# A change to a kernel

A Trainium2 kernel in raw Bass. Each change is traced through the code before it is run; then its result is given, and at the end why.

## The inputs

From the reference program:

~~~python
D_MODEL = 1024
BATCH = 1
SEQ = 2048
DEPTH = 1
CHUNK = 64
PLE_DIM = 256
CONV_DIM = 512
CONV_WIDTH = 31
N_HEADS = 8
N_KV_HEADS = 2
HEAD_DIM = 64
ATTN_DIM = N_HEADS * HEAD_DIM
KV_DIM = N_KV_HEADS * HEAD_DIM
GROUP = N_HEADS // N_KV_HEADS
WINDOW = 128
WINDOW_CHUNKS = WINDOW // CHUNK
ROPE_THETA = 10000.0
D_FF = 2816
FFN_CONV_WIDTH = 3
N_BRANCHES = 2
EPS = 1e-6
IN_DIM = 2 * CONV_DIM + ATTN_DIM + 2 * KV_DIM + N_BRANCHES * D_MODEL
kernel_name = "hybrid_conformer_swa_sink_gated_block"
_drawn_inputs = setup_inputs
def setup_inputs(seed: int = 0) -> dict:
    key = jax.random.key(seed)
    ks = jax.random.split(key, 24)
    L, D = DEPTH, D_MODEL
    gain = lambda k, n: 1.0 + _normal(k, (L, n), 0.05)
    return {
        "x": _normal(ks[0], (BATCH, SEQ, D), 1.0),
        "p": _normal(ks[1], (DEPTH, BATCH, SEQ, PLE_DIM), 1.0),
        "positions": (jnp.arange(SEQ, dtype=jnp.int32)[None, :]
                      + jax.random.randint(ks[2], (BATCH, 1), 0, 1024, dtype=jnp.int32)),
        "g_pre_mix": gain(ks[3], D),
        "w_in": _normal(ks[4], (L, D, IN_DIM), D ** -0.5),
        "conv_dw_w": _normal(ks[5], (L, CONV_WIDTH, CONV_DIM), CONV_WIDTH ** -0.5),
        "conv_dw_b": _normal(ks[6], (L, CONV_DIM), 0.02),
        "conv_ln_g": gain(ks[7], CONV_DIM),
        "conv_ln_b": _normal(ks[8], (L, CONV_DIM), 0.02),
        "w_conv_out": _normal(ks[9], (L, CONV_DIM, D), CONV_DIM ** -0.5),
        "attn_sinks": _normal(ks[10], (L, N_HEADS), 1.0),
        "w_attn_out": _normal(ks[11], (L, ATTN_DIM, D), ATTN_DIM ** -0.5),
        "w_out": _normal(ks[12], (L, D, D), D ** -0.5),
        "g_post_mix": gain(ks[13], D),
        "g_pre_ffn": gain(ks[14], D),
        "w_up": _normal(ks[15], (L, D, 2 * D_FF), D ** -0.5),
        "ffn_dw_w": _normal(ks[16], (L, FFN_CONV_WIDTH, D_FF), FFN_CONV_WIDTH ** -0.5),
        "ffn_dw_b": _normal(ks[17], (L, D_FF), 0.02),
        "w_down": _normal(ks[18], (L, D_FF, D), D_FF ** -0.5),
        "g_post_ffn": gain(ks[19], D),
        "w_ple": _normal(ks[20], (L, PLE_DIM, D), PLE_DIM ** -0.5),
        "w_ple_gate": _normal(ks[21], (L, D, D), D ** -0.5),
    }
def setup_inputs(seed=0):
    import zlib
    import numpy as np
    out = dict(_drawn_inputs(seed))
    spreads = {}
    factors = {'conv_ln_b': 3.695, 'attn_sinks': 8.0, 'ffn_dw_b': 5.066}
    for name, (base, spread) in spreads.items():
        noise = np.random.default_rng([zlib.crc32(name.encode()), seed]).standard_normal(out[name].shape)
        drawn = base * np.exp(spread * noise) if base else spread * noise
        out[name] = __import__('jax').numpy.asarray(drawn.astype(out[name].dtype))
    for name, factor in factors.items():
        out[name] = (out[name] * factor).astype(out[name].dtype)
    return out
~~~

## The kernel

This version passes the check below. Parts that the changes do not touch are left out, as marked.

~~~python
from contextlib import ExitStack
import numpy as np
import concourse.bass as bass
from concourse import mybir
F32 = mybir.dt.float32
F32R = mybir.dt.float32r
I32 = mybir.dt.int32
ALU = mybir.AluOpType
ACT = mybir.ActivationFunctionType
AX = mybir.AxisListType
ds = bass.ds
P = 128
D = 1024
SEQ = 2048
T = 512
CHUNKS = SEQ // T
TT = T // P
KD_ = D // P
CONV = 512
NC = CONV // P
TAPS = 31
HALO = TAPS - 1
EARLY = 15
LATE = TAPS - EARLY
TAPS_A, TAPS_B = 6, 10
HEADS = 8
HD = 64
PAIRS = HEADS // 2
CH = 64
SUB = T // CH
FF = 2816
NF = FF // P
F1 = 16
F2 = NF - F1
PLE = 256
NP = PLE // P
EPS = 1e-6
SCALE = HD ** -0.5
SLOTS = 3
B_GLU = 0
B_QKV = B_GLU + 2 * NC
B_GA = B_QKV + PAIRS + 2
B_MRG = B_GA + KD_
B_WO = B_MRG + 2 * KD_
# ... lines 45 to 48 left out
B_WP = B_DN2 + F2 * KD_ // 8
B_PG = B_WP + NP * KD_ // 8
NB = B_PG + KD_
assert NB == 122 and all(b % 2 == 0 for b in (B_QKV, B_GA, B_MRG, B_WO, B_UP1, B_DN1, B_UP2, B_DN2, B_WP, B_PG, NB))
COLS = {}
def _col(name, n):
    COLS[name] = sum(w for _, w in COLS.values()), n
# ... lines 56 to 59 left out
NCOL = sum(w for _, w in COLS.values())
N_X, N_LN, N_POST, N_PRE, N_PF = range(5)
NORMS = 5
Q_LN, Q_POST, Q_PRE, Q_PF = 0, NC, NC + KD_, NC + 2 * KD_
NQ = NC + 3 * KD_
TWO_PI = 2 * np.pi
# ... lines 66 to 68 left out
MAGIC = 1.5 * 2 ** 23
PI_IN = 3.1415925
def build_kernel(nc, x, p, positions, weights, columns, identity, split_weights, out):
    with ExitStack() as ctx:
        top = [(nc.sbuf_base + 63) // 64 * 64]
        def region(nbytes):
            at = top[0]
            top[0] += (nbytes + 63) // 64 * 64
            assert top[0] <= nc.sbuf_usable_end, top[0]
            return at
        def sb(name, shape, dt, at=None):
            n = 4 * int(np.prod(shape[1:]))
            return nc.alloc_sbuf_tensor_at(name, shape, dt, offset=region(n) if at is None else at)
        K = 1024
        w_hi = sb("w_hi", [P, SLOTS, 8, P], F32R)
        at = region(SLOTS * 4 * K)
        w_lo = sb("w_lo", [P, SLOTS, 8, P], F32R, at)
        w_stage = sb("w_stage", [P, SLOTS, 8, P], F32, at)
        at = region(64 * K)
        u_hi = sb("u_hi", [P, KD_, T], F32R, at)
        u_lo = sb("u_lo", [P, KD_, T], F32R, at + 16 * K)
# ... lines 90 to 96 left out
        at = region(16 * K)
# ... lines 98 to 100 left out
        at = region(4 * (NC * (HALO + T) + NC * T))
# ... lines 102 to 106 left out
        ffn_halo = sb("ffn_halo", [P, NF, 2], F32)
        k_dup = sb("k_dup", [P, 2, CH + T], F32)
        v_odd = sb("v_odd", [P, TT, P], F32)
        v_even = sb("v_even", [P, TT + 1, P], F32)
        at = region(22 * K)
        junk = sb("junk", [P, D], F32, at + 8 * K)
        u_tmp = sb("u_tmp", [P, 2, T], F32, at + 4 * K)
        qT = sb("qT", [P, PAIRS, T], F32, at)
        cos_t = sb("cos_t", [P, T], F32, at + 8 * K)
        sin_t = sb("sin_t", [P, T], F32, at + 10 * K)
        angle = sb("angle", [P, T], F32, at + 14 * K)
        turns = sb("turns", [P, T], F32, at + 16 * K)
        trig = sb("trig", [P, 2, T], F32, at + 18 * K)
        glu_sg = sb("glu_sg", [P, 2, T], F32, at + 12 * K)
        rope_a = sb("rope_a", [P, 2, T], F32, at + 12 * K)
        rope_b = sb("rope_b", [P, 2, T], F32, at + 16 * K)
        prob = sb("prob", [P, 2, PAIRS, P], F32, at + 8 * K)
        probT = sb("probT", [P, 2, PAIRS, P], F32, at + 12 * K)
        v_cur = sb("v_cur", [P, 2, 2, 2, HD], F32, at + 16 * K)
        q_diag = sb("q_diag", [P, 2, PAIRS, P], F32, at + 18 * K)
        silu_c = sb("silu_c", [P, 2, T], F32, at + 8 * K)
        gate_b = sb("gate_b", [P, 2, T], F32, at)
        part_a = sb("part_a", [P, 2, T], F32, at + 4 * K)
        part_b = sb("part_b", [P, 2, T], F32, at + 8 * K)
        y_tmp = sb("y_tmp", [P, 2, T], F32, at + 12 * K)
        h_tmp = sb("h_tmp", [P, 2, T], F32, at + 12 * K)
        g_in = sb("g_in", [P, 2, 2 + T], F32, at)
        g_conv = sb("g_conv", [P, 2, T], F32, at + 4 * K + 64)
        g_act = sb("g_act", [P, 2, T], F32, at + 8 * K + 64)
        f_val = sb("f_val", [P, 2, T], F32, at + 12 * K + 64)
        f_tmp = sb("f_tmp", [P, 2, T], F32, at + 16 * K + 64)
        ple_sg = sb("ple_sg", [P, 2, T], F32, at)
        ple_t = sb("ple_t", [P, 2, T], F32, at + 4 * K)
        pos_i = sb("pos_i", [P, T], I32)
        ssum = sb("ssum", [P, T], F32)
        sq = sb("sq", [P, 2, T], F32)
        diag = sb("diag", [P, TT, P], F32)
        r_ffn = sb("r_ffn", [P, T], F32)
        ident = sb("ident", [P, P], F32)
        ones = sb("ones", [P, P], F32)
        col = sb("col", [P, NCOL], F32)
        prev_bias = sb("prev_bias", [P, CH], F32)
        x_ss = sb("x_ss", [P, TT], F32)
        n_root = sb("n_root", [P, TT], F32)
        n_var = sb("n_var", [P, TT], F32)
        n_r = sb("n_r", [P, TT], F32)
# ... lines 153 to 160 left out
        ps = ctx.enter_context(nc.psum_tensor("ps", [P, 8, T], F32))
        SMALL, BC = 6, 7
        XT_BANK = 2
        QK_BANK = 2, 3, 0, 1, 4
        V_BANK = 5
        GA_BANK = 2
        SC = 0
        PV = 6
        GB_BANK, CV_BANK, AT_BANK = (0, 2), (1, 3), (4, 5)
        WO_BANK = 0, 2, 6, 7, 1, 3, 4, 5
        DN1_BANK = 4
        DN2_BANK = 4, 5, 0, 1
        PLE_BANK = 2, 3, 4, 5, 0, 1, 2, 3
        PG_BANK = 4, 5, 0, 1, 2, 3, 4, 5
        OT_BANK = 6, 7, 0, 1
        def column(name, i=0):
            first, n = COLS[name]
            return col[:, ds(first + i, 1)] if not isinstance(i, int) else col[:, first + i:first + i + 1]
        def column_range(name):
            first, n = COLS[name]
            return col[:, first:first + n]
        def four(ap):
            return ap.rearrange("p (t n) -> p t n", t=TT)
        def sem(name):
            return ctx.enter_context(nc.semaphore(name))
        const_loaded, x_loaded, pos_loaded, p_loaded, out_stored = map(
            sem, ("const_loaded", "x_loaded", "pos_loaded", "p_loaded", "out_stored"))
        w_loaded = [sem(f"w_loaded_{i}") for i in range(SLOTS)]
        w_stored = [sem(f"w_stored_{i}") for i in range(SLOTS)]
        setup = sem("setup")
        block_done = sem("block_done")
        w_hi_ready = sem("w_hi_ready")
        w_lo_ready = sem("w_lo_ready")
        x_squared = sem("x_squared")
        xt_done, h_loaded, ut_ready, u_hi_ready, u_ready = map(
            sem, ("xt_done", "h_loaded", "ut_ready", "u_hi_ready", "u_ready"))
        root_ready, norm_step, diag_ready, bc_ready = map(sem, ("root_ready", "norm_step", "diag_ready", "bc_ready"))
        sq_ready, ss_added, ss_zeroed, ssum_done = map(sem, ("sq_ready", "ss_added", "ss_zeroed", "ssum_done"))
        trig_step, trig_ready, trig_done = map(sem, ("trig_step", "trig_ready", "trig_done"))
        glu_sig, glu_done, halo_in, conv_tap = map(sem, ("glu_sig", "glu_done", "halo_in", "conv_tap"))
        rope_swapped, rope_step, rope_done, k_halo, v_step, v_ready = map(
            sem, ("rope_swapped", "rope_step", "rope_done", "k_halo", "v_step", "v_ready"))
        q_diag_ready, q_zeroed, v_cur_ready, qk_done, sm_step, sm_ready, exp_done, pn_ready, t_done, pt_ready, pv_done, \
            ao_hi, ao_lo, gate_a_ready = map(sem, (
                "q_diag_ready", "q_zeroed", "v_cur_ready", "qk_done", "sm_step", "sm_ready", "exp_done", "pn_ready", "t_done",
                "pt_ready", "pv_done", "ao_hi", "ao_lo", "gate_a_ready"))
        ln_summed, mean_ready, ln_centred, ln_scaled, silu_ready, c_hi, c_lo = map(
            sem, ("ln_summed", "mean_ready", "ln_centred", "ln_scaled", "silu_ready", "c_hi", "c_lo"))
        gate_b_ready, part_a_ready, merged, yt_ready, y_hi_ready, y_lo_ready, y2_out = map(
            sem, ("gate_b_ready", "part_a_ready", "merged", "yt_ready", "y_hi_ready", "y_lo_ready", "y2_out"))
        mid_step, h_mid, u2_hi, u2_lo, r_ffn_ready = map(sem, ("mid_step", "h_mid", "u2_hi", "u2_lo", "r_ffn_ready"))
        ffn_step, g_in_ready, tap0_ready, conv3_done, gelu_ready, val_read, ft_ready, f_hi_ready, f_lo_ready = map(
            sem, ("ffn_step", "g_in_ready", "tap0_ready", "conv3_done", "gelu_ready", "val_read", "ft_ready",
                  "f_hi_ready", "f_lo_ready"))
        d1_out, d2_acc, pt_done, p_hi, p_lo, ple_out = map(sem, ("d1_out", "d2_acc", "pt_done", "p_hi", "p_lo", "ple_out"))
        pn_step = sem("pn_step")
        h3_step, h3_mid, h3_hi, h3_lo, ple_sig, ple_mul, out_ready, ot_done, os_out = map(
            sem, ("h3_step", "h3_mid", "h3_hi", "h3_lo", "ple_sig", "ple_mul", "out_ready", "ot_done", "os_out"))
        SETUPS = 7
        block = ctx.enter_context(nc.Block())
        @block.sync
        def _(sp):
            sp.dma_start(col[:, :], columns).then_inc(const_loaded, 16)
            sp.dma_start(ident[:, :], identity).then_inc(const_loaded, 16)
            def load_x(token):
                sp.dma_start(x_rows[:, :, :], x[ds(token, T), :].rearrange("(t p) d -> p t d", p=P)).then_inc(x_loaded, 16)
            def load_positions(token):
                sp.dma_start(pos_i[:, :], positions[0:1, ds(token, T)].broadcast_to([P, T])).then_inc(pos_loaded, 16)
            load_x(0)
            load_positions(0)
            def load_block(b, c):
                n = c * NB + b
                slot = n % SLOTS
                if n >= SLOTS:
                    sp.wait_ge(block_done, n - SLOTS + 1)
                    if n - SLOTS < NB:
                        sp.wait_ge(w_stored[slot], (n // SLOTS) * 32)
                if c == 0:
                    sp.dma_start(w_stage[:, slot].rearrange("p k n -> p (k n)"), weights[b]).then_inc(w_loaded[slot], 16)
                else:
                    sp.dma_start(w_hi[:, slot].bitcast(F32).rearrange("p k n -> p (k n)"), split_weights[b, 0]).then_inc(w_loaded[slot], 16)
                    sp.dma_start(w_lo[:, slot].bitcast(F32).rearrange("p k n -> p (k n)"), split_weights[b, 1]).then_inc(w_loaded[slot], 16)
            def store_block(b):
                slot = b % SLOTS
                sp.wait_ge(w_lo_ready, b + 1)
                sp.dma_start(split_weights[b, 0], w_hi[:, slot].bitcast(F32).rearrange("p k n -> p (k n)")).then_inc(w_stored[slot], 16)
                sp.dma_start(split_weights[b, 1], w_lo[:, slot].bitcast(F32).rearrange("p k n -> p (k n)")).then_inc(w_stored[slot], 16)
            for c in range(CHUNKS):
                for b in range(NB):
                    if b == B_UP1:
                        sp.wait_ge(c_lo, c * NC + NC)
                        sp.dma_start(p_rows[:, :, :], p[ds(c * T, T), :].rearrange("(t p) d -> p t d", p=P)).then_inc(p_loaded, 16)
                        load_positions(((c + 1) & (CHUNKS - 1)) * T)
                    if c == 0 and b >= SLOTS - 1:
# ... lines 255 to 261 left out
        def _(pool):
            for b in range(NB):
                pool.wait_ge(w_hi_ready, b + 1)
                nc.gpsimd.tensor_tensor(w_lo[:, b % SLOTS], w_stage[:, b % SLOTS], w_hi[:, b % SLOTS].bitcast(F32),
                                        ALU.subtract).then_inc(w_lo_ready, 1)
        @block.scalar
        def _(act):
# ... lines 269 to 277 left out
            def x_square(c, t):
                if t == 0:
                    act.wait_ge(x_loaded, c * 16 + 16)
                copy(junk[:, :], x_rows[:, t], ACT.Square, accum_out=x_ss[:, t:t + 1]).then_inc(x_squared, 1)
                act.wait_ge(x_squared, c * TT + t + 1)
            def root(src, count):
                copy(n_root[:, :], src, ACT.Sqrt, bias=column("eps"), scale=1.0 / count).then_inc(root_ready, 1)
# ... lines 285 to 287 left out
            for c in range(0, CHUNKS):
                def split(half, par):
                    b = 2 * half + par
                    if c * NB + b >= 2:
                        act.wait_ge(block_done, c * NB + b - 1)
                    if c > 0 or b >= NB:
                        return
                    act.wait_ge(w_loaded[b % SLOTS], (b // SLOTS + 1) * 16)
                    copy(w_hi[:, b % SLOTS], w_stage[:, b % SLOTS], ACT.Copy).then_inc(w_hi_ready, 1)
                def split_block(b):
                    split(b // 2, b % 2)
                def done(b):
                    act.wait_ge(block_done, c * NB + b + 1)
                def square(q, src, slot):
                    act.wait_ge(ss_added, c * NQ + q + 1)
                    copy(sq[:, slot], src, ACT.Square).then_inc(sq_ready, 1)
                split(0, 0)
                split(0, 1)
                def u_tiles(i):
                    for n in range(2):
                        act.wait_ge(ut_ready, c * KD_ + 2 * i + (n + 1))
                        copy(u_hi[:, 2 * i + n], u_tmp[:, n], ACT.Copy).then_inc(u_hi_ready, 1)
                for i in range(0, 2):
                    u_tiles(i)
# ... lines 312 to 318 left out
                act.wait_ge(trig_ready, c * 2 + 2)
                copy(cos_t[:, :], trig[:, 1], ACT.Sin).then_inc(trig_done, 1)
                act.wait_ge(out_stored, c * (16 * KD_) + 16 * KD_)
                split_block(B_GLU + 5)
                for j in range(NC):
                    if j >= 2:
                        split(B_GLU // 2 + j + 1, 0)
                    done(B_GLU + max(2 * j + 1, 3))
                    act.wait_ge(glu_done, c * NC + j + 1)
                    copy(glu_sg[:, j % 2], ps[:, 2 * j + 1], ACT.Sigmoid).then_inc(glu_sig, 1)
                    if j >= 2:
                        split(B_GLU // 2 + j + 1, 1)
                for j in range(PAIRS + 1):
                    split_block(B_QKV + j + 2)
                    done(B_QKV + j)
                    if j == 0:
                        act.wait_ge(trig_done, c * 2 + 2)
                    if j >= 2:
                        act.wait_ge(rope_done, c * (PAIRS + 1) + j - 1)
                    for q in range(4):
                        last = copy(rope_b[32 * q:32 * q + 32, j % 2], ps[32 * (q ^ 1):32 * (q ^ 1) + 32, QK_BANK[j]],
                                    ACT.Copy)
                    last.then_inc(rope_swapped, 1)
                def attend_q(i):
                    for s in range(2):
                        now = ds(2 * CH * i + CH * s, CH)
                        copy(q_diag[0:CH, s, :, 0:CH], qT[0:CH, :, now], ACT.Copy)
                        copy(q_diag[CH:P, s, :, CH:P], qT[CH:P, :, now], ACT.Copy).then_inc(q_diag_ready, 1)
                act.wait_ge(rope_done, (c + 1) * (PAIRS + 1))
                act.wait_ge(q_zeroed, c + 1)
                attend_q(0)
                split_block(B_GA + 1)
                done(B_QKV + PAIRS + 1)
                v_new = four(ps[:, V_BANK])
                copy(v_even[CH:P, 0], v_even[CH:P, TT], ACT.Copy)
                copy(v_odd[:, :, :], v_new, ACT.Copy).then_inc(v_step, 1)
                act.wait_ge(v_step, c + 1)
                copy(v_even[0:CH, 0:TT], v_new[0:CH], ACT.Copy)
                copy(v_even[CH:P, 1:TT + 1], v_new[CH:P], ACT.Copy).then_inc(v_ready, 1)
                def attend_exp(i):
                    for s in range(2):
                        act.wait_ge(sm_ready, c * SUB + 2 * i + (s + 1))
                        for a in range(PAIRS):
                            copy(prob[:, s, a], ps[:, SC + s, P * a:P * a + P], ACT.Exp, bias=s_neg[:, s, a:a + 1],
                                 scale=SCALE, accum_out=s_den[:, s, a:a + 1])
                        copy(s_sinke[:, s], s_sink[:, s], ACT.Exp).then_inc(exp_done, 1)
                def attend(i, more):
                    for s, v in enumerate((v_even, v_odd)):
                        src = v[:, ds(i, 1)].rearrange("p o (g d) -> p (o g) d", g=2)
                        for twice in range(2):
                            last = copy(v_cur[:, s, :, twice], src, ACT.Copy)
                        last.then_inc(v_cur_ready, 1)
                    if more:
                        attend_q(i + 1)
                    split(B_GA // 2 + i + 1, 0)
                    split(B_GA // 2 + i + 1, 1)
                    for s in range(2):
                        act.wait_ge(t_done, c * SUB + 2 * i + (s + 1))
                        copy(probT[:, s], four(ps[:, PV + s]), ACT.Copy).then_inc(pt_ready, 1)
                    for s in range(2):
                        copy(gate_a[:, 2 * i + s], ps[:, GA_BANK + s], ACT.Sigmoid).then_inc(gate_a_ready, 1)
                    for s in range(2):
                        act.wait_ge(pv_done, c * SUB + 2 * i + (s + 1))
                        now = ds(2 * CH * i + CH * s, CH)
                        ao = four(ps[:, PV + s])
                        copy(ca_hi[0:CH, NC:, now], ao[0:CH, :, 0:CH], ACT.Copy)
                        copy(ca_hi[CH:P, NC:, now], ao[CH:P, :, CH:P], ACT.Copy).then_inc(ao_hi, 1)
                    if more:
                        attend_exp(i + 1)
                act.wait_ge(v_ready, c + 1)
                attend_exp(0)
                for i in range(0, SUB // 2 - 1):
                    attend(i, True)
                attend(SUB // 2 - 1, False)
                def gate_b_tile(i, n):
                    act.wait_ge(merged, c * KD_ + 2 * i + (n + 1))
                    copy(gate_b[:, n], ps[:, GB_BANK[n]], ACT.Sigmoid).then_inc(gate_b_ready, 1)
                def centred_square(j):
                    act.wait_ge(ln_centred, c * NC + j + 1)
                    square(Q_LN + j, conv_acc[:, j], j % 2)
# ... lines 399 to 409 left out
                for j in range(NC):
# ... lines 411 to 414 left out
                    act.wait_ge(silu_ready, c * NC + j + 1)
                    copy(ca_hi[:, j], silu_c[:, j % 2], ACT.Copy).then_inc(c_hi, 1)
                    if j == 1:
                        split_block(B_MRG + 5)
                def merge_y(i):
                    for n in range(2):
                        act.wait_ge(yt_ready, c * KD_ + 2 * i + (n + 1))
                        copy(y_hi[:, 2 * i + n], y_tmp[:, n], ACT.Copy).then_inc(y_hi_ready, 1)
                split_block(B_MRG + 6)
                merge_y(0)
# ... lines 425 to 437 left out
                def out_projection(j):
                    done(B_WO + max(j, 3))
                    square(Q_POST + j, ps[:, WO_BANK[j]], j % 2)
                    copy(acc[:, j], ps[:, WO_BANK[j]], ACT.Copy).then_inc(y2_out, 1)
                for b in range(2, 6):
                    split_block(B_WO + b)
# ... lines 444 to 458 left out
                def mid_tiles(i):
                    for n in range(2):
                        act.wait_ge(ss_added, c * NQ + Q_PRE + 2 * i + (n + 1))
                        act.wait_ge(h_mid, c * KD_ + 2 * i + (n + 1))
                        copy(y_hi[:, 2 * i + n], h[:, 2 * i + n], ACT.Identity, bias=0.0,
                             scale=column("g_pre_ffn", 2 * i + n)).then_inc(u2_hi, 1)
                        copy(sq[:, n], h[:, 2 * i + n], ACT.Square).then_inc(sq_ready, 1)
# ... lines 466 to 474 left out
                act.wait_ge(bc_ready, c * NORMS + N_PRE + 1)
                copy(r_ffn[:, :], ps[:, BC], ACT.Copy).then_inc(r_ffn_ready, 1)
                split_block(B_UP1 + 5)
                def up(i, n, first_block, first_tile, splits=True):
# ... lines 479 to 488 left out
                    act.wait_ge(ft_ready, item)
                    copy(f_hi[:, 2 * i + (first_tile % F1 + n)], f_tmp[:, n], ACT.Copy).then_inc(f_hi_ready, 1)
                up(0, 0, B_UP1, 0, splits=False)
                split_block(B_UP1 + 6)
# ... lines 493 to 499 left out
                for i in range(0, KD_ // 2):
                    for n in range(2):
                        split(B_DN1 // 2 + 2 * i + (n + 1), 0)
                        split(B_DN1 // 2 + 2 * i + (n + 1), 1)
                        copy(acc[:, 2 * i + n], ps[:, DN1_BANK + n], ACT.Copy).then_inc(d1_out, 1)
                for k in range(NP):
                    act.wait_ge(pt_done, c * NP + k + 1)
                    copy(f_hi[:, F1 - NP + k], ps[:, PV + k], ACT.Copy).then_inc(p_hi, 1)
                for i in range(0, F2 // 2):
                    for n in range(2):
# ... lines 510 to 519 left out
                for j in range(6):
                    if j == 0:
                        split(B_WP // 2 + 1, 0)
                    done(B_WP + j // 4)
                    copy(ple[:, j], ps[:, PLE_BANK[j]], ACT.Copy).then_inc(ple_out, 1)
                def h3_tiles(i):
                    for n in range(2):
                        act.wait_ge(h3_mid, c * KD_ + 2 * i + (n + 1))
                        copy(y_hi[:, 2 * i + n], h[:, 2 * i + n], ACT.Copy).then_inc(h3_hi, 1)
                h3_tiles(0)
                split(B_PG // 2, 1)
# ... lines 531 to 535 left out
                for j in range(6, KD_):
                    copy(ple[:, j], ps[:, PLE_BANK[j]], ACT.Copy).then_inc(ple_out, 1)
                def ple_gate(j):
                    done(B_PG + max(j, 3))
                    act.wait_ge(out_ready, c * KD_ + j + 1)
                    copy(ple_sg[:, j % 2], ps[:, PG_BANK[j]], ACT.Sigmoid).then_inc(ple_sig, 1)
                def out_rows(f):
                    act.wait_ge(ot_done, c * KD_ + f + 1)
                    copy(ple[:, f], ps[:, OT_BANK[f % 4]], ACT.Copy).then_inc(os_out, 1)
                    act.wait_ge(os_out, c * KD_ + f + 5)
                    act.dma_start(out[ds(c * T, T), P * f:P * f + P].rearrange("(t p) d -> p t d", p=P),
                                  four(ple[:, f])).then_inc(out_stored, 16)
# ... lines 548 to 574 left out
        def _(pe):
            pe.wait_ge(const_loaded, 32)
            pe.wait_ge(setup, SETUPS)
            for c in range(0, CHUNKS):
                def ready(b):
                    if c == 0:
                        pe.wait_ge(w_lo_ready, b + 1)
                    else:
                        n = c * NB + b
                        slot = n % SLOTS
                        first = -(-(NB - slot) // SLOTS)
                        pe.wait_ge(w_loaded[slot], 16 * first + 32 * (n // SLOTS + 1 - first))
                def product(bank, b, kk, hi, lo, start, stop):
                    slot = (c * NB + b) % SLOTS
                    nc.tensor.matmul(bank, w_hi[:, slot, kk], hi, start=start, stop=False)
                    nc.tensor.matmul(bank, w_hi[:, slot, kk], lo, start=False, stop=False)
                    return nc.tensor.matmul(bank, w_lo[:, slot, kk], hi, start=False, stop=stop)
                def full_block(b, bank, hi, lo, between=None):
                    ready(b)
                    for k in range(8):
                        if k == 4 and between is not None:
                            between()
                        last = product(ps[:, bank], b, k, hi[:, k], lo[:, k], k == 0, k == 7)
                    last.then_inc(block_done, 1)
                def four_by_tile(b, banks, hi, lo, hi_there, lo_there):
                    for k in range(8):
# ... lines 601 to 611 left out
                        if k % 2 == 1:
                            last.then_inc(block_done, 1)
                def token_sums(n, q_end):
                    pe.wait_ge(ss_added, c * NQ + (q_end + 2))
                    for t in range(TT):
                        last = nc.tensor.matmul(ps[:, SMALL, t:t + 1], ssum[:, P * t:P * t + P], ones[:, 0:1],
                                                start=True, stop=True)
                    last.then_inc(ssum_done, 1)
                def spread(n):
                    pe.wait_ge(diag_ready, c * NORMS + (n + 1))
                    nc.tensor.matmul(ps[:, BC], ones[:, :], diag[:, :, :].rearrange("p t n -> p (t n)"),
                                     start=True, stop=True).then_inc(bc_ready, 1)
                pe.wait_ge(x_loaded, c * 16 + 16)
                pe.wait_ge(ple_sig, c * KD_ + 2)
                for f in range(KD_):
                    if f >= 4:
                        pe.wait_ge(h_loaded, c * KD_ + f - 3)
                    for t in range(TT):
                        last = nc.tensor.transpose(ps[:, XT_BANK + f % 4, P * t:P * t + P], x_rows[:, t, P * f:P * f + P], ident[:, :])
                    last.then_inc(xt_done, 1)
                pe.wait_ge(os_out, c * KD_ + 4)
                spread(N_X)
                pe.wait_ge(h_loaded, c * KD_ + KD_)
                four_by_tile(B_GLU, (0, 1, 2, 3), u_hi, u_lo, u_hi_ready, u_ready)
                for b in range(4, 8):
                    full_block(B_GLU + b, b, u_hi, u_lo)
                for j in range(PAIRS + 1):
                    glu_tile = QK_BANK[j] // 2
                    pe.wait_ge(glu_done, c * NC + (glu_tile + 3))
                    full_block(B_QKV + j, QK_BANK[j], u_hi, u_lo)
                ready(B_QKV + PAIRS + 1)
                v_slot = (c * NB + B_QKV + PAIRS + 1) % SLOTS
                for t in range(TT):
                    tok = slice(P * t, P * t + P)
                    for k in range(8):
                        nc.tensor.matmul(ps[:, V_BANK, tok], u_hi[:, k, tok], w_hi[:, v_slot, k], start=(k == 0), stop=False)
                        nc.tensor.matmul(ps[:, V_BANK, tok], u_lo[:, k, tok], w_hi[:, v_slot, k], start=False, stop=False)
                        last = nc.tensor.matmul(ps[:, V_BANK, tok], u_hi[:, k, tok], w_lo[:, v_slot, k], start=False, stop=(k == 7))
                last.then_inc(block_done, 1)
                pe.wait_ge(rope_done, c * (PAIRS + 1) + 4)
                def scores(i):
                    for s in range(2):
                        pe.wait_ge(q_diag_ready, c * SUB + 2 * i + (s + 1))
                        for a in range(PAIRS):
                            lhs = q_diag[:, s, a]
                            g = a // 2
                            if s == 0:
                                nc.tensor.matmul(ps[:, SC, P * a:P * a + CH], lhs, k_dup[:, g, ds(2 * CH * i + CH, CH)],
                                                 start=True, stop=True)
                                last = nc.tensor.matmul(ps[:, SC, P * a + CH:P * a + P], lhs, k_dup[:, g, ds(2 * CH * i, CH)],
                                                        start=True, stop=True)
                            else:
                                last = nc.tensor.matmul(ps[:, SC + 1, P * a:P * a + P], lhs,
                                                        k_dup[:, g, ds(2 * CH * i + CH, 2 * CH)], start=True, stop=True)
                        last.then_inc(qk_done, 1)
                def attend(i, more):
                    for n in range(2):
                        ready(B_GA + 2 * i + n)
                        pe.wait_ge(gate_a_ready, c * KD_ + 2 * i + (n + 1))
                        for k in range(8):
                            last = product(ps[:, GA_BANK + n], B_GA + 2 * i + n, k, u_hi[:, k], u_lo[:, k], k == 0, k == 7)
                        last.then_inc(block_done, 1)
                    for s in range(2):
                        pe.wait_ge(pn_ready, c * SUB + 2 * i + (s + 1))
                        pe.wait_ge(ao_lo, c * SUB + 2 * i + (s + 1))
                        for a in range(PAIRS):
                            last = nc.tensor.transpose(ps[:, PV + s, P * a:P * a + P], prob[:, s, a], ident[:, :])
                        last.then_inc(t_done, 1)
                    if more:
                        scores(i + 1)
                    for s in range(2):
                        pe.wait_ge(pt_ready, c * SUB + 2 * i + (s + 1))
                        pe.wait_ge(v_cur_ready, c * SUB + 2 * i + (s + 1))
                        for a in range(PAIRS):
                            last = nc.tensor.matmul(ps[:, PV + s, P * a:P * a + P],
                                                    v_cur[:, s, a // 2].rearrange("p t d -> p (t d)"), probT[:, s, a],
                                                    start=True, stop=True)
                        last.then_inc(pv_done, 1)
                scores(0)
                for i in range(0, SUB // 2 - 1):
                    attend(i, True)
                attend(SUB // 2 - 1, False)
                def attention_outs(i, b):
                    ready(b)
                    for n in range(2):
                        pe.wait_ge(merged, c * KD_ + 2 * i + (n + 1))
                        for k in range(NC):
                            last = product(ps[:, AT_BANK[n]], b, NC * n + k, ca_hi[:, NC + k], ca_lo[:, NC + k],
                                           k == 0, k == NC - 1)
                    last.then_inc(block_done, 1)
                def conv_outs(i, b):
                    ready(b)
                    pe.wait_ge(merged, c * KD_ + 2 * i + 2)
                    for k in range(NC):
                        pe.wait_ge(c_lo, c * NC + (k + 1))
                        for n in range(2):
                            last = product(ps[:, CV_BANK[n]], b, 2 * k + n, ca_hi[:, k], ca_lo[:, k], k == 0, k == NC - 1)
                    last.then_inc(block_done, 1)
                def conv_mean():
                    pe.wait_ge(ao_lo, c * SUB + (SUB + 2))
                    pe.wait_ge(ln_summed, c * (NC - 1) + NC - 1)
                    nc.tensor.matmul(ps[:, BC], ones[:, :], ssum[:, :], start=True, stop=True).then_inc(mean_ready, 1)
                full_block(B_MRG, GB_BANK[0], u_hi, u_lo)
                pe.wait_ge(gate_a_ready, c * KD_ + (KD_ + 2))
                full_block(B_MRG + 1, GB_BANK[1], u_hi, u_lo, between=conv_mean)
                attention_outs(0, B_MRG + 2)
                token_sums(N_LN, Q_LN + NC)
# ... lines 719 to 744 left out
                def up_pair(i, n, first_block, first_tile):
                    pe.wait_ge(val_read, c * NF + 2 * i + (first_tile + n + 1))
                    for half in range(2):
                        full_block(first_block + 4 * i + 2 * n + half, 2 * n + half, y_hi, y_lo)
# ... lines 749 to 752 left out
                for i in range(0, KD_ // 2):
                    for n in range(2):
                        pe.wait_ge(d1_out, c * KD_ + 2 * i + (n + 1))
                        for k in range(F1):
# ... lines 757 to 760 left out
                            if k % 8 == 7:
                                last.then_inc(block_done, 1)
                pe.wait_ge(p_loaded, c * 16 + 16)
                for k in range(NP):
# ... lines 765 to 771 left out
                for j in range(KD_):
# ... lines 773 to 776 left out
                    for k in range(F2):
# ... lines 778 to 783 left out
                        if q % 8 == 7:
                            last.then_inc(block_done, 1)
                def ple_out_tile(j):
                    if j == 0:
# ... lines 788 to 792 left out
                    for k in range(NP):
# ... lines 794 to 797 left out
                        if q % 8 == 7:
                            last.then_inc(block_done, 1)
                for j in range(6):
                    if j == 3:
# ... lines 802 to 806 left out
                def out_tile(f):
                    pe.wait_ge(out_ready, c * KD_ + f + 3)
                    if f >= 4:
                        pe.wait_ge(os_out, c * KD_ + f + 1)
                    for t in range(TT):
                        last = nc.tensor.transpose(ps[:, OT_BANK[f % 4], P * t:P * t + P], h[:, f, P * t:P * t + P],
                                                   ident[:, :])
                    last.then_inc(ot_done, 1)
# ... lines 815 to 830 left out
        def _(dve):
            V = nc.vector
# ... lines 833 to 862 left out
                def trig_link(ins):
                    step[0] += 1
                    ins.then_inc(trig_step, 1)
                    dve.wait_ge(trig_step, c * 14 + step[0])
# ... lines 867 to 879 left out
            for c in range(0, CHUNKS):
                def done(b):
                    dve.wait_ge(block_done, c * NB + b + 1)
                def zero_sum(which):
                    V.memset(ssum[:, :], 0.0).then_inc(ss_zeroed, 1)
                def add_square(q, slot, which):
                    dve.wait_ge(ss_zeroed, c * 4 + (which + 1))
                    dve.wait_ge(sq_ready, c * NQ + q + 1)
                    dve.wait_ge(ss_added, c * NQ + q + 2)
                    V.tensor_tensor(ssum[:, :], ssum[:, :], sq[:, slot], ALU.add).then_inc(ss_added, 1)
                def load_h(first, end):
                    for j in range(first, end):
                        dve.wait_ge(xt_done, c * KD_ + j + 1)
                        V.tensor_scalar(h[:, j], ps[:, XT_BANK + j % 4], 1.0, None, ALU.mult).then_inc(h_loaded, 1)
# ... lines 894 to 908 left out
                def tap(j, t, count, beside):
                    src = conv_in[:, j, ds(t, T)]
                    dst = conv_acc[:, j]
                    if isinstance(t, int) and t == 0:
                        V.tensor_scalar(dst, src, column("conv_w", j * TAPS), column("conv_b", j),
                                        ALU.mult, ALU.add).then_inc(conv_tap, 1)
                    else:
                        dve.wait_ge(conv_tap, c * (NC * TAPS) + (count - beside + 1))
                        V.scalar_tensor_tensor(dst, src, column("conv_w", t + j * TAPS), dst, ALU.mult,
                                               ALU.add).then_inc(conv_tap, 1)
                def early_taps(pair, first, end):
                    for t in range(first, end):
                        for n in range(2):
                            tap(2 * pair + n, t, 2 * (pair * EARLY + t) + n, 2)
                def glu(pair):
                    for j in (2 * pair, 2 * pair + 1):
                        dve.wait_ge(glu_sig, c * NC + j + 1)
                        V.tensor_tensor(conv_in[:, j, HALO:], ps[:, 2 * j], glu_sg[:, j % 2], ALU.mult).then_inc(glu_done, 1)
                    dve.wait_ge(glu_done, c * NC + 2 * pair + 4)
                dve.wait_ge(glu_sig, c * NC + 1)
                V.tensor_copy(conv_in[:, :, 0:HALO], conv_halo[:, :, :]).then_inc(halo_in, 1)
                dve.wait_ge(halo_in, c + 1)
                glu(0)
                early_taps(0, 0, EARLY)
                glu(1)
                V.tensor_copy(conv_halo[:, :, :], conv_in[:, :, T:])
                dve.wait_ge(trig_done, c * 2 + 2)
                V.tensor_copy(k_dup[:, :, 0:CH], k_dup[:, :, T:T + CH]).then_inc(k_halo, 1)
                dve.wait_ge(k_halo, c + 1)
                for j in range(PAIRS + 1):
                    early_taps(1, min(EARLY, 4 * j), min(EARLY, 4 * j + 4))
                    if j == PAIRS:
                        V.memset(q_diag[:, :, :, :], 0.0).then_inc(q_zeroed, 1)
                    at = (c * (PAIRS + 1) + j) * 2
                    done(B_QKV + j)
                    dve.wait_ge(rope_swapped, c * (PAIRS + 1) + j + 1)
                    V.tensor_tensor(rope_a[:, j % 2], ps[:, QK_BANK[j]], cos_t[:, :], ALU.mult).then_inc(rope_step, 1)
                    V.tensor_tensor(rope_b[:, j % 2], rope_b[:, j % 2], sin_t[:, :], ALU.mult).then_inc(rope_step, 1)
                    dve.wait_ge(rope_step, at + 2)
                    if j < PAIRS:
                        V.tensor_tensor(qT[:, j], rope_a[:, j % 2], rope_b[:, j % 2], ALU.add).then_inc(rope_done, 1)
                    else:
                        for g in range(2):
                            for to in range(2):
                                last = V.tensor_tensor(k_dup[CH * to:CH * to + CH, g, CH:], rope_a[CH * g:CH * g + CH, j % 2],
                                                       rope_b[CH * g:CH * g + CH, j % 2], ALU.add)
                        last.then_inc(rope_done, 1)
                    dve.wait_ge(rope_done, c * (PAIRS + 1) + j + 1)
                def score_maxima(i):
                    first = i == 0
                    step = [0 if first else 1]
                    def link(ins):
                        step[0] += 1
                        ins.then_inc(sm_step, 1)
                        dve.wait_ge(sm_step, c * (SUB // 2 * 4 + 1) + i * 4 + step[0])
                    for s in range(2):
                        scores = four(ps[:, SC + s])
                        dve.wait_ge(qk_done, c * SUB + 2 * i + (s + 1))
                        if s == 0 and first:
                            link(V.tensor_tensor(scores[:, :, CH:], scores[:, :, CH:],
                                                 prev_bias[:, :].unsqueeze(1).broadcast_to([P, PAIRS, CH]), ALU.add))
                            V.memset(prev_bias[:, :], 0.0)
                        link(V.tensor_reduce(s_max[:, s], scores, AX.X, ALU.max))
                        link(V.scalar_tensor_tensor(s_m[:, s], s_max[:, s], SCALE, column_range("sinks"), ALU.mult, ALU.max))
                        V.tensor_tensor(s_sink[:, s], column_range("sinks"), s_m[:, s], ALU.subtract)
                        V.tensor_scalar(s_neg[:, s], s_m[:, s], -1.0, None, ALU.mult).then_inc(sm_ready, 1)
                def attend(i, more):
                    step = [0]
                    def link(ins):
                        step[0] += 1
                        ins.then_inc(pn_step, 1)
                        dve.wait_ge(pn_step, c * (SUB // 2 * 4) + i * 4 + step[0])
                    def taps(first, end):
                        for n in range(first, end):
                            tap(n % NC, i * (LATE // NC) + (EARLY + n // NC), i * LATE + (NC * EARLY + n), NC)
                    for s in range(2):
                        dve.wait_ge(exp_done, c * SUB + 2 * i + (s + 1))
                        link(V.tensor_tensor(s_den[:, s], s_den[:, s], s_sinke[:, s], ALU.add))
                        link(V.reciprocal(s_rec[:, s], s_den[:, s]))
                        V.tensor_tensor(prob[:, s], prob[:, s], s_rec[:, s].unsqueeze(2).broadcast_to([P, PAIRS, P]),
                                        ALU.mult).then_inc(pn_ready, 1)
                    taps(0, TAPS_A if more else LATE)
                    if more:
                        score_maxima(i + 1)
                        taps(TAPS_A, TAPS_B)
                    for s in range(2):
                        dve.wait_ge(ao_hi, c * SUB + 2 * i + (s + 1))
                        now = ds(2 * CH * i + CH * s, CH)
                        ao = four(ps[:, PV + s])
                        V.tensor_tensor(ca_lo[0:CH, NC:, now], ao[0:CH, :, 0:CH], ca_hi[0:CH, NC:, now].bitcast(F32), ALU.subtract)
                        V.tensor_tensor(ca_lo[CH:P, NC:, now], ao[CH:P, :, CH:P], ca_hi[CH:P, NC:, now].bitcast(F32),
                                        ALU.subtract).then_inc(ao_lo, 1)
                    if more:
                        taps(TAPS_B, LATE)
                        dve.wait_ge(conv_tap, c * (NC * TAPS) + NC * EARLY + i * LATE + LATE)
                score_maxima(0)
                for i in range(0, SUB // 2 - 1):
# ... lines 1006 to 1051 left out
                def normed(j, gain, step):
                    V.scalar_tensor_tensor(h_tmp[:, j % 2], acc[:, j], column(gain, j), ps[:, BC],
                                           ALU.mult, ALU.mult).then_inc(step, 1)
                def residual(j, step, there):
                    dve.wait_ge(step, c * KD_ + j + 1)
                    V.tensor_tensor(h[:, j], h[:, j], h_tmp[:, j % 2], ALU.add).then_inc(there, 1)
# ... lines 1058 to 1084 left out
                        def value():
                            done(first_block + (3 if together else 4 * i + 2 * n + 1))
                            V.tensor_tensor(f_val[:, n], ps[:, banks[n] + 1], r_ffn[:, :], ALU.mult).then_inc(val_read, 1)
# ... lines 1088 to 1154 left out
def _tiles(w, rows, cols):
    return [w[r * P:(r + 1) * P, n * P:(n + 1) * P] for r, n in zip(rows, cols)]
def weight_stream(w_in, w_conv_out, w_attn_out, w_out, w_up, w_down, w_ple, w_ple_gate):
    tiles = []
    def column_of(w, n, rows=None):
        tiles.extend(_tiles(w, rows or range(w.shape[0] // P), [n] * (len(rows) if rows else w.shape[0] // P)))
    def four_by_tile(w, columns):
        for k in range(8):
            for n in columns:
                tiles.extend(_tiles(w, [k], [n]))
    def pairs(w, js, second):
        for j in js:
            column_of(w, j)
            column_of(w, second + j)
# ... lines 1169 to 1203 left out
def column_array(g_pre_mix, conv_dw_w, conv_dw_b, conv_ln_g, conv_ln_b, g_post_mix, g_pre_ffn, ffn_dw_w, ffn_dw_b,
                 g_post_ffn, attn_sinks):
    def cols(v):
        return v.reshape(-1, P).T
    def taps(w):
        return w.T.reshape(-1, P, w.shape[0]).transpose(1, 0, 2).reshape(P, -1)
# ... lines 1210 to 1212 left out
    parts = {
# ... lines 1214 to 1217 left out
        "inv_freq": np.tile(inv_freq, P // half)[:, None], "sin_sign": sign[:, None],
# ... lines 1219 to 1221 left out
def kernel(x, p, positions, g_pre_mix, w_in, conv_dw_w, conv_dw_b, conv_ln_g, conv_ln_b, w_conv_out, attn_sinks,
# ... lines 1223 to 1238 left out
    args = {k: nc.dram_tensor(f"in_{k}", a.shape, mybir.dt.from_np(a.dtype), kind="ExternalInput").ap()
            for k, a in arrays.items()}
    split_weights = nc.dram_tensor("split_weights", (NB, 2, P, 8 * P), F32, kind="Internal").ap()
    out = nc.dram_tensor("out_h", (SEQ, D), F32, kind="ExternalOutput").ap()
# ... lines 1243 to 1246 left out
~~~

## The check

Each version is built for the chip and then run in the instruction-level simulator with its race detector on. The run must end, and the outputs must be finite and agree with the reference within bounds. A version can fail by a data race, a semaphore race, a deadlock, NaN or inf, wrong values, a read of memory that it has not written, or a refusal by the build. The simulator fills memory that was never written with NaN and refuses most reads of bytes that still belong to an earlier tile.

## Change 1, to the kernel above

~~~diff
--- before.py
+++ after.py
@@ -137,6 +137,7 @@
         f_tmp = sb("f_tmp", [P, 2, T], F32, at + 16 * K + 64)
         ple_sg = sb("ple_sg", [P, 2, T], F32, at)
         ple_t = sb("ple_t", [P, 2, T], F32, at + 4 * K)
+        v_feat = sb("v_feat", [P, T], F32)
         pos_i = sb("pos_i", [P, T], I32)
         ssum = sb("ssum", [P, T], F32)
         sq = sb("sq", [P, 2, T], F32)
@@ -198,8 +199,8 @@
         sq_ready, ss_added, ss_zeroed, ssum_done = map(sem, ("sq_ready", "ss_added", "ss_zeroed", "ssum_done"))
         trig_step, trig_ready, trig_done = map(sem, ("trig_step", "trig_ready", "trig_done"))
         glu_sig, glu_done, halo_in, conv_tap = map(sem, ("glu_sig", "glu_done", "halo_in", "conv_tap"))
-        rope_swapped, rope_step, rope_done, k_halo, v_step, v_ready = map(
-            sem, ("rope_swapped", "rope_step", "rope_done", "k_halo", "v_step", "v_ready"))
+        rope_swapped, rope_step, rope_done, k_halo, v_out, vt_done, v_step, v_ready = map(
+            sem, ("rope_swapped", "rope_step", "rope_done", "k_halo", "v_out", "vt_done", "v_step", "v_ready"))
         q_diag_ready, q_zeroed, v_cur_ready, qk_done, sm_step, sm_ready, exp_done, pn_ready, t_done, pt_ready, pv_done, \
             ao_hi, ao_lo, gate_a_ready = map(sem, (
                 "q_diag_ready", "q_zeroed", "v_cur_ready", "qk_done", "sm_step", "sm_ready", "exp_done", "pn_ready", "t_done",
@@ -328,27 +329,30 @@
                     copy(glu_sg[:, j % 2], ps[:, 2 * j + 1], ACT.Sigmoid).then_inc(glu_sig, 1)
                     if j >= 2:
                         split(B_GLU // 2 + j + 1, 1)
+                def attend_q(i):
+                    for s in range(2):
+                        now = ds(2 * CH * i + CH * s, CH)
+                        copy(q_diag[0:CH, s, :, 0:CH], qT[0:CH, :, now], ACT.Copy)
+                        copy(q_diag[CH:P, s, :, CH:P], qT[CH:P, :, now], ACT.Copy).then_inc(q_diag_ready, 1)
                 for j in range(PAIRS + 1):
                     split_block(B_QKV + j + 2)
+                    if j == PAIRS:
+                        act.wait_ge(rope_done, c * (PAIRS + 1) + PAIRS)
+                        act.wait_ge(q_zeroed, c + 1)
+                        attend_q(0)
                     done(B_QKV + j)
                     if j == 0:
                         act.wait_ge(trig_done, c * 2 + 2)
-                    if j >= 2:
+                    if 2 <= j < PAIRS:
                         act.wait_ge(rope_done, c * (PAIRS + 1) + j - 1)
                     for q in range(4):
                         last = copy(rope_b[32 * q:32 * q + 32, j % 2], ps[32 * (q ^ 1):32 * (q ^ 1) + 32, QK_BANK[j]],
                                     ACT.Copy)
                     last.then_inc(rope_swapped, 1)
-                def attend_q(i):
-                    for s in range(2):
-                        now = ds(2 * CH * i + CH * s, CH)
-                        copy(q_diag[0:CH, s, :, 0:CH], qT[0:CH, :, now], ACT.Copy)
-                        copy(q_diag[CH:P, s, :, CH:P], qT[CH:P, :, now], ACT.Copy).then_inc(q_diag_ready, 1)
-                act.wait_ge(rope_done, (c + 1) * (PAIRS + 1))
-                act.wait_ge(q_zeroed, c + 1)
-                attend_q(0)
                 split_block(B_GA + 1)
                 done(B_QKV + PAIRS + 1)
+                copy(v_feat[:, :], ps[:, V_BANK], ACT.Copy).then_inc(v_out, 1)
+                act.wait_ge(vt_done, c + 1)
                 v_new = four(ps[:, V_BANK])
                 copy(v_even[CH:P, 0], v_even[CH:P, TT], ACT.Copy)
                 copy(v_odd[:, :, :], v_new, ACT.Copy).then_inc(v_step, 1)
@@ -639,19 +643,13 @@
                     glu_tile = QK_BANK[j] // 2
                     pe.wait_ge(glu_done, c * NC + (glu_tile + 3))
                     full_block(B_QKV + j, QK_BANK[j], u_hi, u_lo)
-                ready(B_QKV + PAIRS + 1)
-                v_slot = (c * NB + B_QKV + PAIRS + 1) % SLOTS
-                for t in range(TT):
-                    tok = slice(P * t, P * t + P)
-                    for k in range(8):
-                        nc.tensor.matmul(ps[:, V_BANK, tok], u_hi[:, k, tok], w_hi[:, v_slot, k], start=(k == 0), stop=False)
-                        nc.tensor.matmul(ps[:, V_BANK, tok], u_lo[:, k, tok], w_hi[:, v_slot, k], start=False, stop=False)
-                        last = nc.tensor.matmul(ps[:, V_BANK, tok], u_hi[:, k, tok], w_lo[:, v_slot, k], start=False, stop=(k == 7))
-                last.then_inc(block_done, 1)
+                full_block(B_QKV + PAIRS + 1, V_BANK, u_hi, u_lo)
                 pe.wait_ge(rope_done, c * (PAIRS + 1) + 4)
                 def scores(i):
                     for s in range(2):
                         pe.wait_ge(q_diag_ready, c * SUB + 2 * i + (s + 1))
+                        if i == 0 and s == 0:
+                            pe.wait_ge(rope_done, (c + 1) * (PAIRS + 1))
                         for a in range(PAIRS):
                             lhs = q_diag[:, s, a]
                             g = a // 2
@@ -664,6 +662,11 @@
                                 last = nc.tensor.matmul(ps[:, SC + 1, P * a:P * a + P], lhs,
                                                         k_dup[:, g, ds(2 * CH * i + CH, 2 * CH)], start=True, stop=True)
                         last.then_inc(qk_done, 1)
+                def value_rows():
+                    pe.wait_ge(v_out, c + 1)
+                    for t in range(TT):
+                        last = nc.tensor.transpose(ps[:, V_BANK, P * t:P * t + P], v_feat[:, P * t:P * t + P], ident[:, :])
+                    last.then_inc(vt_done, 1)
                 def attend(i, more):
                     for n in range(2):
                         ready(B_GA + 2 * i + n)
@@ -688,6 +691,7 @@
                                                     start=True, stop=True)
                         last.then_inc(pv_done, 1)
                 scores(0)
+                value_rows()
                 for i in range(0, SUB // 2 - 1):
                     attend(i, True)
                 attend(SUB // 2 - 1, False)
@@ -936,8 +940,7 @@
                 V.tensor_copy(k_dup[:, :, 0:CH], k_dup[:, :, T:T + CH]).then_inc(k_halo, 1)
                 dve.wait_ge(k_halo, c + 1)
                 for j in range(PAIRS + 1):
-                    early_taps(1, min(EARLY, 4 * j), min(EARLY, 4 * j + 4))
-                    if j == PAIRS:
+                    if j == PAIRS - 1:
                         V.memset(q_diag[:, :, :, :], 0.0).then_inc(q_zeroed, 1)
                     at = (c * (PAIRS + 1) + j) * 2
                     done(B_QKV + j)
@@ -954,6 +957,9 @@
                                                        rope_b[CH * g:CH * g + CH, j % 2], ALU.add)
                         last.then_inc(rope_done, 1)
                     dve.wait_ge(rope_done, c * (PAIRS + 1) + j + 1)
+                    if j < PAIRS - 1:
+                        early_taps(1, 4 * j, 4 * j + 4)
+                early_taps(1, 4 * (PAIRS - 1), EARLY)
                 def score_maxima(i):
                     first = i == 0
                     step = [0 if first else 1]
~~~

### Trace

1. The diff, hunk by hunk.
   - `v_feat`, [P, T] F32, 2048 bytes per partition, in its own region.
   - Two semaphores, `v_out` and `vt_done`.
   - ACT: `attend_q(0)` moves to the top of trip j == PAIRS, behind `rope_done` c*5+4 and `q_zeroed` c+1. The wait for `rope_done` (c+1)*5 leaves ACT. The swap's own wait is limited to j = 2, 3. Bank 5 is copied to `v_feat`, then ACT waits for `vt_done`.
   - PE: the V product becomes `full_block(B_QKV + PAIRS + 1, V_BANK, ...)`. `scores(0)` takes a wait for `rope_done` (c+1)*5. `value_rows` transposes `v_feat` into bank 5.
   - DVE: `early_taps(1, ...)` moves behind rope tiles 0 to 2, with the rest behind the loop, and the memset of `q_diag` moves from j == 4 to j == 3.

2. `v_feat` and its order. ACT writes it after `done(B_QKV + 5)` and PE reads it after `v_out` c+1. Its rewrite in the next chunk comes after ACT has waited for this chunk's `vt_done`. The total of the regions cannot be formed, since the allocations at lines 90 to 106 and 153 to 160 are left out. Growth is 2 KiB.

3. Does the V product still give the right layout? `full_block` computes w.T @ u, so bank 5 holds [feature, token], 512 columns, 2 KiB, one bank. Each transpose of `v_feat[:, 128t:128t+128]` gives [token, feature] at columns 128t. That is what `four(ps[:, V_BANK])` expects. Three products per k are kept, start at k == 0 and stop at k == 7, and `block_done` still rises by one. The transposes are fp32 into an fp32 bank, with 128 partitions and a 128-wide identity.

4. Bank 5 between engines: the PE product precedes ACT's copy through `block_done`, the transposes wait for `v_out`, and ACT's read waits for `vt_done` c+1. The copy's completion carries `v_out`, so it cannot overlap the transposes.

5. Can the new waits form a cycle? For c = 0, ACT at j = 4 waits for `rope_done` 4 and `q_zeroed` 1. DVE gives both in trip 3: `q_zeroed` 1 at its head, and `rope_done` 4 from `rope_swapped` 4, which ACT issued before. ACT then swaps j = 4, DVE brings `rope_done` to 5, and PE passes `scores(0)` and reaches `value_rows`. ACT has issued `v_out` before waiting for `vt_done`, and PE's `scores(0)` does not need V. No cycle appears. Chunk 3 has the same offsets: `rope_done` 19, then 20.

6. Conv taps. Trips j = 0, 1, 2 run t = 0..3, 4..7, 8..11, and the trailing call runs 12..14. That is 15 taps per tile in unchanged order, so the counts 2*(15 + t) + n still match `conv_tap`.

7. What went with ACT's `rope_done` (c+1)*5 wait? It guarded qT, and it kept later scratch writes behind DVE's last rope reads. qT is complete at count c*5+4, since trips 0 to 3 write it. The K result is read only by PE, which has the new wait. `prob` (8K to 12K) over `cos_t`/`sin_t` is written in `attend_exp(0)` after `sm_ready`, which DVE raises after trip 4. `v_cur` (16K to 18K) over `rope_b[:, 0]` is written later still on ACT. These close with `act.wait_ge(sm_ready, ...)`.

8. The moved memset. `q_diag = sb("q_diag", [P, 2, PAIRS, P], F32, at + 18 * K)` holds 2*4*128*4 = 4096 bytes, so it covers at+18K to at+22K. `rope_b = sb("rope_b", [P, 2, T], F32, at + 16 * K)` also holds 4096 bytes: slot 0 is 16K to 18K and slot 1 is 18K to 20K. Slot 1 is therefore exactly `q_diag[:, 0]`, the s = 0 half. Both use the `at` of the same `region(22 * K)`.

9. Who uses slot 1? Trips j = 1 and j = 3 do. Before the change the memset stood in trip 4, after DVE's `dve.wait_ge(rope_done, c*5 + 4)`, so trip 3 was finished, and trip 4 uses slot 0. Now it stands at the head of trip 3, before `dve.wait_ge(rope_swapped, c*5 + 4)`.

10. Is ACT's swap of trip 3 ordered with it? For c = 0, ACT does `split_block(B_QKV + 5)`, `done(B_QKV + 3)`, then `rope_done` >= 2, raised by DVE trip 1. It then writes `rope_b[32q:32q+32, 1]` from bank 1. The memset is issued after DVE has seen `rope_done` 3 and run taps 8..11.
   - Memset before swap would need ACT to wait for `q_zeroed` or something after it. ACT's wait for `q_zeroed` comes only at j == 4, and `rope_done` 2 precedes the memset.
   - Through PE: the trip 3 block waits for weights and for `glu_done` c*4 + 1//2 + 3 = 3. Nothing there comes from the memset, and the weight path of SP, Pool and ACT does not wait for it either.
   - Swap before memset would need DVE to have seen `rope_swapped` 4; it has seen 3.
   Neither direction is ordered, so two engines write 18K to 20K on all 128 partitions with nothing between them. This is a data race in chunk 0.

11. What do the values do? With memset first, the swap puts raw q into all of `q_diag[:, 0]`, and DVE multiplies it by `sin_t` in place. `attend_q(0)` fills only the diagonal halves, so the off-diagonal quarters that should be zero hold finite rope products and the s = 0 scores of i = 0 mix the two heads. With swap first, the memset wipes the swapped q before DVE's sine multiply, and pair 3 loses its sine term. Both orders give wrong finite values.

12. The other half of `q_diag`, 20K to 22K, lies over `trig[:, 1]`. The wait for `trig_done` c*2+2 before the rope loop covers it. The refills for i >= 1 still touch only diagonal halves.

13. Weighing. Layout, bank 5, the wait cycle, tap counts and the removed ACT wait hold. The memset at j == PAIRS - 1 overlaps `rope_b[:, 1]` of the same trip and has no order with ACT's swap. The missing order exists whichever side runs first, and it is met in the first chunk, before any output is compared. The wrong values are its consequence and rank second. The forecast is that the race detector reports a data race on the bytes shared by `q_diag` and `rope_b`.

Verdict before the run: it fails with a data race (chance of passing: 3 in 100).

### Result

The version failed with a data race.

~~~text
RaceCondition: Single-core race (core 0)
WRITE(q_diag_87) without proper synchronization with prior op WRITE(rope_b_83) which is Activation instruction #46, but this WRITE is only synchronized with Activation instructions through #44.
Prior Instruction I-2331 : ACT Activation wait:S[rope_done]>=2 out=[dt.float32@rope_b_83_set+512:[[1024, 32], [1, 512]]] in=[dt.float32@ps_set+131584:[[4096, 32], [1, 512]], 0, 1, 0] func=ActivationFunctionType.Copy 
Current Instruction I-20152 : DVE Memset out=[dt.float32@q_diag_87_set:[[1024, 128], [1, 1024]]] mode=Const constant=0  update:S[q_zeroed]++1
~~~

## Trying a fix

Steps 8 to 10 found this fault. The DVE memset of `q_diag` covers `rope_b[:, 1]`. The prior ACT write, behind `rope_done` >= 2, is trip 3's swap from bank 1; DVE is synchronized only through ACT #44, not #46. The memset must follow trip 3's `rope_done` 4.

~~~diff
--- before.py
+++ after.py
@@ -941,5 +941,5 @@
                 dve.wait_ge(k_halo, c + 1)
                 for j in range(PAIRS + 1):
-                    if j == PAIRS - 1:
+                    if j == PAIRS:
                         V.memset(q_diag[:, :, :, :], 0.0).then_inc(q_zeroed, 1)
                     at = (c * (PAIRS + 1) + j) * 2
~~~

At the head of trip 4, DVE has waited for `rope_swapped` 4 and `rope_done` 4, so slot 1 is finished; trip 4 uses only slot 0, below `q_diag`. ACT waits for `q_zeroed` before swapping trip 4, but DVE issues the memset before waiting for that swap, so no cycle forms. Counts and space stay the same. The remaining risk is a fault in the early `attend_q(0)` or the V transposes that the first race hid. Chance of passing: 90 in 100.

The patched version passed the check.

The run confirms that the memset in trip 4 is ordered with the swap of trip 3; it was not run on a chip. The patch cures the fault and keeps the rest of the change. It gives up the earlier zeroing: ACT's `attend_q(0)` again waits for a memset issued after trip 3. "The memset must follow trip 3's `rope_done` 4" holds only while the bytes are shared; a separate region for `q_diag` would also do, given the space.

## Why change 1 failed

The rule, from the byte layout: scratch laid over a double-buffer slot may be written only when every earlier use of the slot's bytes is ordered before that write, and the slot may be used again only after the last use of what was written there. The zeros of `q_diag` have to last until the scores are done, so here the memset has to follow the last use of slot 1, which is in trip 3. In the first kernel the memset stood in trip 4, behind `dve.wait_ge(rope_done, c * (PAIRS + 1) + j + 1)` of trip 3.

The Trainium skill's architecture overview calls unsynced concurrent access to the same memory a real hazard on a chip.

The trace in hindsight. Steps 8 to 10 decided it: the overlap, then both directions tested and found without a wait.

One clause of step 7 is false, without effect on the forecast: the K result is not read only by PE, since in the next chunk DVE copies `k_dup[:, :, T:T + CH]` to the front, after its own wait for `rope_done` at the end of trip 4. Step 11 holds as to the values, and its first case reaches further: the refills of every i touch only diagonal halves, so the s = 0 scores of i = 0 to 3 would all mix the two heads (not run).

Step 2 left the space total open. The patched version built with `v_feat` in its own region, which settles that those 2 KiB fit. It also keeps the V layout, the bank 5 hand-over, the tap order and the ACT wait taken away, so those closings stand.

To carry over. When a write to a buffer laid over shared scratch moves to another loop trip, compare its byte range with each double-buffer slot by trip parity, and look for a wait in both directions against the engine that fills that slot.
